# A change to a kernel

A Trainium2 kernel in raw Bass. Each change is traced through the code before it is run; then its result is given, and at the end why.

## The inputs

From the reference program:

~~~python
D_MODEL = 1024
BATCH = 1
SEQ = 512
DEPTH = 2
CHUNK = 64
Q_BLOCK = 128
EPS = 1e-6
SSD_HEAD_DIM = 64
SSD_WIDTH = D_MODEL // 2
SSD_HEADS = SSD_WIDTH // SSD_HEAD_DIM
SSD_GROUPS = 2
SSD_STATE = 64
CONV_WIDTH = 4
XBC_WIDTH = SSD_WIDTH + 2 * SSD_GROUPS * SSD_STATE
POOL_WINDOWS = (2, 4, 8, 16)
POOL_GROUPS = len(POOL_WINDOWS)
POOL_WIDTH = D_MODEL // 4
POOL_GROUP_DIM = POOL_WIDTH // POOL_GROUPS
SB_HEAD_DIM = 64
SB_WIDTH = D_MODEL // 4
SB_HEADS = SB_WIDTH // SB_HEAD_DIM
MIX_WIDTH = SSD_WIDTH + POOL_WIDTH + SB_WIDTH
IN_WIDTH = SSD_WIDTH + XBC_WIDTH + SSD_HEADS + POOL_WIDTH + 3 * SB_WIDTH
PEER_HEADS = 8
PEER_TOPK = 16
N_KEYS = 128
N_EXPERTS = N_KEYS * N_KEYS
PEER_QDIM = 256
PEER_HALF = PEER_QDIM // 2
PEER_BLOCK = 128
kernel_name = "hybrid_ssd_pool_stickbreak_peer"
_drawn_inputs = setup_inputs
def setup_inputs(seed: int = 0):
    key = jax.random.key(seed)
    ks = jax.random.split(key, 22)
    L, D = DEPTH, D_MODEL
    f32 = jnp.float32
    nrm = jax.random.normal
    dt0 = jnp.exp(jax.random.uniform(ks[9], (L, SSD_HEADS), f32,
                                     float(np.log(1e-3)), float(np.log(1e-1))))
    return {
        'x': nrm(ks[0], (BATCH, SEQ, D), f32),
        'c': nrm(ks[1], (BATCH, D), f32),
        'ada_w': nrm(ks[2], (L, D, 6 * D), f32) * (0.5 * D ** -0.5),
        'ada_b': nrm(ks[3], (L, 6 * D), f32) * 0.01,
        'mix_norm_g': 1.0 + 0.05 * nrm(ks[4], (L, D), f32),
        'ffn_norm_g': 1.0 + 0.05 * nrm(ks[5], (L, D), f32),
        'w_in': nrm(ks[6], (L, D, IN_WIDTH), f32) * D ** -0.5,
        'conv_w': nrm(ks[7], (L, CONV_WIDTH, XBC_WIDTH), f32) * CONV_WIDTH ** -0.5,
        'conv_b': nrm(ks[8], (L, XBC_WIDTH), f32) * 0.01,
        'dt_bias': dt0 + jnp.log(-jnp.expm1(-dt0)),
        'a_log': jnp.log(jax.random.uniform(ks[10], (L, SSD_HEADS), f32, 1.0, 16.0)),
        'd_skip': 1.0 + 0.05 * nrm(ks[11], (L, SSD_HEADS), f32),
        'ssd_norm_g': 1.0 + 0.05 * nrm(ks[12], (L, SSD_WIDTH), f32),
        'pool_w': nrm(ks[13], (L, POOL_GROUPS, POOL_GROUP_DIM, POOL_GROUP_DIM), f32) * POOL_GROUP_DIM ** -0.5,
        'pool_scale': 1.0 + 0.1 * nrm(ks[14], (L, POOL_WIDTH), f32),
        'w_out': nrm(ks[15], (L, MIX_WIDTH, D), f32) * MIX_WIDTH ** -0.5,
        'peer_wq': nrm(ks[16], (L, D, PEER_HEADS * PEER_QDIM), f32) * D ** -0.5,
        'peer_keys': nrm(ks[17], (L, PEER_HEADS, 2, N_KEYS, PEER_HALF), f32) * PEER_HALF ** -0.5,
        'peer_u': nrm(ks[18], (L, N_EXPERTS, D), f32) * D ** -0.5,
        'peer_v': nrm(ks[19], (L, N_EXPERTS, D), f32),
        'final_norm_g': 1.0 + 0.05 * nrm(ks[20], (D,), f32),
    }
def setup_inputs(seed=0):
    import zlib
    import numpy as np
    out = dict(_drawn_inputs(seed))
    spreads = {}
    factors = {'conv_b': 3.489}
    for name, (base, spread) in spreads.items():
        noise = np.random.default_rng([zlib.crc32(name.encode()), seed]).standard_normal(out[name].shape)
        drawn = base * np.exp(spread * noise) if base else spread * noise
        out[name] = jnp.asarray(drawn.astype(out[name].dtype))
    for name, factor in factors.items():
        out[name] = (out[name] * factor).astype(out[name].dtype)
    return out
~~~

## The kernel

This version passes the check below. Parts that the changes do not touch are left out, as marked.

~~~python
from contextlib import ExitStack
import concourse.bass as bass
from concourse import mybir
F32 = mybir.dt.float32
F32R = mybir.dt.float32r
U32 = mybir.dt.uint32
ALU = mybir.AluOpType
ACT = mybir.ActivationFunctionType
AX = mybir.AxisListType
P = 128
LAYERS = 2
D = 1024
KT = D // P
T = 512
# ... lines 15 to 21 left out
N_IN = 18
# ... lines 23 to 26 left out
N_KEYS = 128
OUT0 = N_IN
# ... lines 29 to 31 left out
STREAM = EV0 + N_KEYS
# ... lines 33 to 42 left out
FIRST_ADA = (0, 2, 1, 4, 3, 6, 5, 7)
assert sorted(FIRST_ADA) == list(range(KT))
# ... lines 45 to 71 left out
    if not GATE0 <= n < GATE1:
        return []
    i = n - GATE0
    first = i // 2 * 3 + i % 2
    return [q for q in ([first] if i % 2 == 0 else [first, first + 1]) if q < QUADS]
assert [q for n in range(N_KEYS) for q in quads_of(n)] == list(range(QUADS))
STORES = 4
STORE_KEYS = N_KEYS // STORES
def stores_of(n):
    return [(c, part) for c in range(GSTORED) for part in range(STORES)
            if (c + 1) * CHUNK_QUADS - 1 in quads_of(n - part)]
assert sum(len(stores_of(n)) for n in range(N_KEYS)) == GSTORED * STORES
RING = 5
UG = HK + EXTRA
GATHERS = 2 * UG
U_GATHERS = [0] * N_KEYS
for _n in range(GATHER0, GATE0):
    U_GATHERS[_n] = 2 if _n < GATHER0 + 4 else 1
for _n in range(GATE0, GATE1):
    U_GATHERS[_n] = 2 if len(quads_of(_n + 1)) < 2 or _n % GATE_LOOP == 0 or _n % 16 == 12 else 1
for _n in range(GATE1, N_KEYS - 1):
# ... lines 93 to 99 stand in the diff
          ("w_dt", KT * HEADS), ("pool_w", 2 * P)]
PCOL = {}
_c = 0
for _n, _w in PARAMS:
    PCOL[_n] = (_c, _w)
# ... lines 105 to 110 stand in the diff
Y_BANK = (3, 4, 5, 2)
ATT_BANK = (((2, 0), (3, 0), (4, 0), (3, 384)), ((5, 0), (6, 0), (7, 0), (6, 384)))
ATT_FROM = (2, 5)
ATT_OUT = (2, 2)
RHS_PARTS = 2 * KT + 1
HI_PARTS = 2 * KT + 5
SCORES = 5
OUT_PARTS = 12
class Steps:
    def __init__(self, eng, sem, settled=None):
        self.eng, self.sem, self.settled, self.n = eng, sem, settled, 0
    def settle(self):
        self.eng.sem_inc(self.settled, 1)
    def mark(self, ins):
        ins.then_inc(self.sem, 1)
        self.n += 1
        return self.n
    def link(self, ins):
        ins.then_inc(self.sem, 1)
        self.n += 1
        self.eng.wait_ge(self.sem, self.n)
def build(nc, xT, cT, final_g, adaw, wst, params, keysT, u_0, u_1, v_0, v_1, g_dram, a_dram, outT):
    u_rows, v_rows = (u_0, u_1), (v_0, v_1)
    ctx = ExitStack()
    with ctx:
# ... lines 136 to 160 left out
        hH = sb("hH", [P, KT, T], F32R)
        hL = sb("hL", [P, KT, T], F32R)
        w_raw = sb("w_raw", [P, RAWS, D])
        w_hi = [sb(f"w_hi{s}", [P, KT, P], F32R) for s in range(2)]
        w_lo = [sb(f"w_lo{s}", [P, KT, P], F32R) for s in range(2)]
# ... lines 166 to 196 left out
        pj = sb("pj", [P, N_IN, PJW], where=mixer)
# ... lines 198 to 237 left out
        sb("r_pad", [P, N_IN * PJW], where=router)
# ... lines 239 to 295 left out
        banks = ctx.enter_context(nc.psum_tensor("banks", [P, 8, T], F32))
        bank = [banks[:, i, :] for i in range(8)]
# ... lines 298 to 316 left out
        s_tile = sem("tile_done")
        s_taken = sem("tile_taken")
# ... lines 319 to 429 left out
        def _(sp):
# ... lines 431 to 434 left out
            def load_w(l, n):
                g = l * STREAM + n
# ... lines 437 to 464 left out
            for l in range(LAYERS):
                for n in range(0 if l > 0 else RAWS, STREAM):
# ... lines 467 to 483 left out
                    if EV0 + 6 <= n < STREAM - 2 and (n - EV0 + 2) % GROUP == 0:
# ... lines 485 to 494 left out
        def _(pool):
# ... lines 496 to 528 left out
            def lo(l, n):
                g = l * STREAM + n
                pool.wait_ge(s_tile, g - 1)
                pool.wait_ge(s_wh, g + 1)
                pool.tensor_tensor(w_lo[g % 2][:, :, :].rearrange("p a b -> p (a b)"), w_raw[:, g % RAWS, :],
                                   w_hi[g % 2][:, :, :].rearrange("p a b -> p (a b)").bitcast(F32),
                                   ALU.subtract).then_inc(s_wl, 1)
# ... lines 536 to 546 left out
            for l in range(LAYERS):
# ... lines 548 to 551 left out
                for n in range(POOL_LO0, POOL_LO1):
                    if n == POOL_LO0:
                        pool.wait_ge(s_wl, l * STREAM + n)
                    lo(l, n)
# ... lines 556 to 564 left out
        def _(act):
            steps = Steps(act, s_act)
            def hi(l, n):
                g = l * STREAM + n
                if g == LAYERS * STREAM:
                    return
                act.wait_ge(s_raw[g % RAWS], (g // RAWS + 1) * 16)
                if g >= 2:
                    act.wait_ge(s_tile, g - 1)
                nc.scalar.activation(w_hi[g % 2][:, :, :].rearrange("p a b -> p (a b)"), w_raw[:, g % RAWS, :],
                                     ACT.Copy).then_inc(s_wh, 1)
# ... lines 576 to 580 left out
            def norm_root(m):
                act.wait_ge(s_ssum, m + 1)
                seed_root(bank[3][:, 0:P], slice(0, P), eps_x, s_root)
            def root_table():
                nc.scalar.preload_act_table_set("natural_log_exp_and_others")
            def normed_hi(l, which):
                for k in range(KT):
                    act.wait_ge(s_nrm, l * 2 * KT + (which * KT + k + 1))
                    nc.scalar.activation(hH[:, k, :], h32[:, k, :], ACT.Identity,
                                         bias=mod[:, 3 * which, k:k + 1]).then_inc(s_hh, 1)
            def ada_rows(at, i):
                n = at * ADA_SETS + i
                act.wait_ge(s_adat, n * KT + KT)
                if n >= 2:
                    act.wait_ge(s_adam, n - 1)
                nc.scalar.activation(row_place(n), bank[ADA_BANK[at][i]][:, :], ACT.Copy).then_inc(s_arow, 1)
            act.wait_ge(s_cin, 16)
            nc.scalar.activation(tiny[:, 0, 0:KT], cond[:, :], ACT.Silu).then_inc(s_cond, 1)
            for l in range(LAYERS):
                root_table()
                for k in range(KT):
                    if l > 0:
                        act.wait_ge(s_x, (l - 1) * KT + k + 1)
# ... lines 604 to 615 stand in the diff
                normed_hi(l, 0)
                def conv_silu(j):
                    act.wait_ge(s_conv, l * CONVS + j + 1)
                    nc.scalar.activation(xbc[:, j, :], xbc[:, j, :], ACT.Silu).then_inc(s_xbc, 1)
                def seg_exp(tt):
                    for g in range(2):
                        act.wait_ge(s_seg, l * 8 + tt * 2 + g + 1)
                        nc.scalar.activation(seg[:, g, :], seg[:, g, :], ACT.Exp).then_inc(s_exp, 1)
                def att_exps(h):
                    act.wait_ge(s_zv, l * SCORES + h + 2)
                    if h >= 2:
                        act.wait_ge(s_nlk, l * 4 + h - 1)
                    else:
                        act.wait_ge(s_y, l * NT + NT)
                    steps.link(nc.scalar.activation(ez[h % 2][:, :], zs[h][:, :], ACT.Abs))
                    nc.scalar.activation(ez[h % 2][:, :], ez[h % 2][:, :], ACT.Exp, scale=-1.0).then_inc(s_ez, 1)
                def att_logs(h):
                    act.wait_ge(s_ez, l * 4 + h + 1)
                    nc.scalar.activation(ez[h % 2][:, :], ez[h % 2][:, :], ACT.Ln, bias=ones[:, 0:1]).then_inc(s_lg, 1)
                def tile_copy(n):
                    scale = HD ** -0.5 if n in (Q0, Q0 + PAIR) else 1.0
                    nc.scalar.activation(pj[:, n, PAD:PJW], bank[n % 2][:, :], ACT.Copy, scale=scale).then_inc(s_taken, 1)
                for n in range(N_IN - 1):
# ... lines 639 to 645 left out
                    hi(l, n + 2)
                    tile_copy(n)
                    if 1 <= n <= CONVS:
                        conv_silu(n - 1)
                    if n == 2:
                        act.wait_ge(s_dtg, l + 1)
                        nc.scalar.activation(dt_part, bank[4][:, :], ACT.Copy).then_inc(s_dtp, 1)
                    if n == 3:
                        act.wait_ge(s_dt1, l + 1)
                        nc.scalar.activation(tiny[:, 3, :], tiny[:, 2, :], ACT.Exp)
                        nc.scalar.activation(tiny[:, 4, 0:HEADS], pcol("a_log"), ACT.Exp).then_inc(s_dt2, 1)
                        act.wait_ge(s_dt3, l + 1)
                        nc.scalar.activation(tiny[:, 6, :], tiny[:, 5, :], ACT.Ln).then_inc(s_dt4, 1)
                    if l == 0 and n == KT + 1:
                        ada_rows(0, 1)
                    if n == Z0 + 4:
                        act.wait_ge(s_taken, l * TAKEN + Z0 + 4 + 2)
                        nc.scalar.activation(pj[:, Z0:Z0 + 4, PAD:PJW], pj[:, Z0:Z0 + 4, PAD:PJW], ACT.Silu).then_inc(s_zsi, 1)
                att_exps(0)
                att_exps(1)
                nc.scalar.preload_act_table_set("natural_log")
                att_logs(0)
# ... lines 668 to 676 stand in the diff
                seed_root(bank[1][:, 0:2 * P], slice(P, 3 * P), eps_y, s_yroot)
                act.wait_ge(s_pmv, l + 1)
                nc.scalar.activation(hH[:, 4:6, :], mixed[:, 4:6, :], ACT.Copy).then_inc(s_hh, 1)
                act.wait_ge(s_vt, l + 1)
                for j in range(2):
                    ins = nc.scalar.activation(v_tok[:, :, j * P:(j + 1) * P],
                                               bank[5 + j][:, :].rearrange("p (t c) -> p t c", t=NT), ACT.Copy)
                ins.then_inc(s_vtv, 1)
                def att_weights(h):
                    act.wait_ge(s_arg, l * 4 + h + 1)
                    nc.scalar.activation(arg[h % 2][:, :], arg[h % 2][:, :], ACT.Exp).then_inc(s_w, 1)
                for g in range(2):
                    act.wait_ge(s_ymix, l * 2 + g + 1)
                    nc.scalar.activation(hH[:, 2 * g:2 * g + 2, :], mixed[:, 2 * g:2 * g + 2, :], ACT.Copy).then_inc(s_hh, 1)
                att_weights(0)
                att_weights(1)
                att_exps(2)
                hi(l, OUT0 + 2)
                att_exps(3)
                nc.scalar.preload_act_table_set("natural_log")
                att_logs(2)
                att_logs(3)
                root_table()
                act.wait_ge(s_ayv, l * 2 + 1)
                nc.scalar.activation(hH[:, 6, :], mixed[:, 6, :], ACT.Copy).then_inc(s_hh, 1)
                hi(l, OUT0 + 3)
                att_weights(2)
                hi(l, OUT0 + 4)
                att_weights(3)
                hi(l, OUT0 + 5)
                act.wait_ge(s_ayv, l * 2 + 2)
                nc.scalar.activation(hH[:, 7, :], mixed[:, 7, :], ACT.Copy).then_inc(s_hh, 1)
                hi(l, OUT0 + 6)
                hi(l, OUT0 + 7)
                act.wait_ge(s_rhs, l * RHS_PARTS + KT + 1)
                for k in range(KT - 1):
                    act.wait_ge(s_taken, l * TAKEN + OUT0 + k + 3)
                    norm_square(k)
                    if k == 3:
# ... lines 716 to 723 stand in the diff
                    hi(l, WQ0 + n + 2)
                    act.wait_ge(s_sc, l * N_Q + n + 1)
                    nc.scalar.activation(qT[:, s, :], bank[s][:, :], ACT.Copy).then_inc(s_taken, 1)
                    if n == N_Q - 1:
                        nc.scalar.preload_act_table_set("gelu_and_others")
                    if l == 0 and n in (5, 9):
                        ada_rows(1, (n - 5) // 4)
                if l == 0:
                    ada_rows(1, 2)
                for n in range(N_KEYS):
                    for q in quads_of(n):
                        act.wait_ge(s_oh, l * QUADS + q + 1)
                        for t in range(QUAD):
                            oh = oneh[q % OH_SLOTS][:, 1, t, :]
                            ins = nc.scalar.activation(oh, oh, ACT.Copy, scale=idxT[:, 2, q * QUAD + t:q * QUAD + t + 1])
                        ins.then_inc(s_gh, 1)
                    hi(l, U0 + n + 2)
                    p = n // 2
                    if n % 2 == 0 and l * GROUPS + p // 2 > 0:
                        act.wait_ge(s_ast[p % 2], (l * GROUPS + p // 2) * 16)
                    nc.scalar.activation(act_out[:, p % 2, n % 2, :], bank[n % 2][:, 0:TD], ACT.Gelu).then_inc(s_taken, 1)
# ... lines 745 to 783 left out
                for b in range(N_KEYS):
# ... lines 785 to 787 left out
                    if b < N_KEYS - 1:
                        hi(l, EV0 + b + 2)
            root_table()
            for k in range(KT):
                act.wait_ge(s_x, (LAYERS - 1) * KT + k + 1)
                norm_square(k)
            norm_root(2 * LAYERS)
        @block.tensor
        def _(pe):
            mm = nc.tensor.matmul
            steps = Steps(pe, None, s_pset)
            def project(l, n, s, tokens=None):
                t = slice(0, T) if tokens is None else tokens
                pe.wait_ge(s_wh, l * STREAM + n + 1)
                pe.wait_ge(s_wl, l * STREAM + n + 1)
                pe.wait_ge(s_taken, l * TAKEN + n + 1)
                for k in range(KT):
                    for a, b in ((w_hi, hH), (w_hi, hL), (w_lo, hH)):
                        last = mm(bank[s][:, 0:t.stop - t.start], a[s][:, k, :], b[:, k, t],
                                  start=(k == 0 and a is w_hi and b is hH),
                                  stop=(k == KT - 1 and a is w_lo))
                last.then_inc(s_tile, 1)
            def project_pair(l, n, rhs):
# ... lines 811 to 825 stand in the diff
                        pe.wait_ge(s_sq, m * KT + k + 1)
                    elif k == 0:
                        pe.wait_ge(s_sq, m * KT + 4)
                    for j in range(NT):
                        last = mm(bank[3][32 * j:32 * j + 32, 0:P], ones[:, 0:32], h32[:, k, j * P:(j + 1) * P],
                                  start=(k == 0), stop=(k == KT - 1))
                last.then_inc(s_ssum, 1)
            def root_rows(out, c):
                for j in range(NT):
                    last = mm(out[:, j * P:(j + 1) * P], ident[:, 32 * j:32 * j + 1].broadcast_to([P, P]),
                              nrm[:, 2, c:c + P], start=True, stop=True)
                return last
            def norm_rows(m):
                pe.wait_ge(s_nroot, m + 1)
                root_rows(bank[2], 0).then_inc(s_rows, 1)
            pe.sem_inc(s_taken, 2)
            pe.sem_inc(s_scv, 2)
            pe.sem_inc(s_sc, 2)
            pe.sem_inc(s_gv, 2)
            pe.wait_ge(s_cond, 1)
            for l in range(LAYERS):
                def ada_chunk(at, c):
                    n = at * ADA_CHUNKS + c
                    i, k = c // KT, c % KT
                    if at == 0 and i >= 1 and k == 0:
                        pe.wait_ge(s_arow, i)
                    first, final = 0, KT - 1
                    if n < KT:
                        first, final = FIRST_ADA[0], FIRST_ADA[-1]
                    pe.wait_ge(*ada_sem(n))
                    for j in range(ADA_GROUPS):
                        last = mm(bank[ADA_BANK[at][i]][32 * j:32 * j + 32, :],
                                  tiny[:, 0, k:k + 1].broadcast_to([P, 32]),
                                  ada_place(n)[:, j * T:(j + 1) * T], start=(k == first), stop=(k == final))
                    last.then_inc(s_adat, 1)
                def modulation(at, i, b):
                    n = at * ADA_SETS + i
                    pe.wait_ge(s_arow, n + 1)
                    out = bank[b][:, i * 2 * KT:(i + 1) * 2 * KT].rearrange("p (j m) -> p m j", m=T // P)
                    for m in range(T // P):
                        ins = mm(out[:, m, :], row_place(n)[:, m * P:(m + 1) * P], ident[:, 0:P:P // ADA_GROUPS], start=True, stop=True)
                    ins.then_inc(s_adam, 1)
                if l == 0:
                    for c in FIRST_ADA[0:3]:
                        ada_chunk(0, c)
                    pe.wait_ge(s_const, 11)
                norm_groups(2 * l)
# ... lines 873 to 882 stand in the diff
                    ada_chunk(0, KT)
                dta = tiny[:, 7, :].rearrange("p (t h) -> p t h", t=NT)
                def dt_groups():
                    pe.wait_ge(s_h32, l + 1)
                    w_dt = PCOL["w_dt"][0]
                    for k in range(KT):
                        last = mm(bank[4][32 * (k % 4):32 * (k % 4) + 32, :],
                                  par[:, w_dt + k * HEADS:w_dt + k * HEADS + 32], h32[:, k, :],
                                  start=(k < 4), stop=(k >= 4))
                    last.then_inc(s_dtg, 1)
                def dt_tokens():
                    pe.wait_ge(s_dtp, l + 1)
                    if l == 0:
                        pe.wait_ge(s_const, 16)
                    for tt in range(NT):
                        last = mm(bank[4][:, tt * HEADS:(tt + 1) * HEADS], dt_part[:, tt * P:(tt + 1) * P], dt_sum,
                                  start=True, stop=True)
                    last.then_inc(s_dtm, 1)
                def decay_sums():
                    pe.wait_ge(s_dta, l + 1)
                    mm(bank[5][:, 64:96], tri_le[:, :], tiny[:, 7, :], start=True, stop=True)
                    mm(bank[5][:, 96:128], ones[:, :], tiny[:, 7, :], start=True, stop=True).then_inc(s_acs, 1)
# ... lines 905 to 917 left out
                def c_by_b():
# ... lines 919 to 921 left out
                    for g in range(2):
                        r = slice(64 * g, 64 * g + 64)
                        for tt in range(NT):
                            t = slice(tt * P, (tt + 1) * P)
                            last = mm(bank[5 - 2 * g][:, t], xbc[r, 4, t], xbc[r, 5, t], start=True, stop=True)
                        last.then_inc(s_cb, 1)
                def decay_rows(tt):
                    for g in range(2):
# ... lines 930 to 933 left out
                        for h in range(4):
                            last = mm(bank[2 if g == 0 else 6][:, h * P:(h + 1) * P],
# ... lines 936 to 938 left out
                def scan_step(tt):
# ... lines 940 to 944 left out
                    for g in range(2):
                        pe.wait_ge(s_sm, l * 8 + tt * 2 + g + 1)
                        for h in range(4):
                            hh = 4 * g + h
                            last = mm(bank[3][:, hh * HD:(hh + 1) * HD], smat[:, g, h * P:(h + 1) * P],
                                      xdt[:, tt, hh * HD:(hh + 1) * HD], start=True, stop=True)
                    if tt >= 1:
                        pe.wait_ge(s_st, l * 3 + tt)
                        for g in range(2):
                            r = slice(64 * g, 64 * g + 64)
                            last = mm(bank[4 + g][:, g * 256:(g + 1) * 256], xbc[r, 5, tt * P:(tt + 1) * P],
                                      state[r, :], start=True, stop=True)
                    if tt < NT - 1:
                        pe.wait_ge(s_xdd, l * 3 + tt + 1)
                        for g in range(2):
                            r = slice(64 * g, 64 * g + 64)
                            last = mm(bank[5][r, 0:256], b_tok[:, tt, r], xdd[:, g * 256:(g + 1) * 256],
# ... lines 962 to 971 left out
                def pool_mixed():
# ... lines 973 to 975 left out
                    for j in range(2):
                        last = mm(bank[2 + 4 * j][:, :], pw[:, j, :], pooled[:, j, :], start=True, stop=True)
                    last.then_inc(s_pm, 1)
                def score(h, i, b, o):
                    r = slice(64 * (h % 2), 64 * (h % 2) + 64)
                    j = h // 2 * PAIR
                    return mm(bank[b][:, o:o + W4[i]], pj[r, K0 + j, PAD + i * P:PAD + (i + 1) * P],
                              pj[r, Q0 + j, PAD + i * P:PJW], start=True, stop=True)
                for n in range(2, N_IN):
                    project(l, n, n % 2)
                    if l == 0 and n != KT + 1:
                        ada_chunk(0, KT + n - 1 if n <= KT else KT + n - 2)
# ... lines 988 to 1028 left out
                def att_scores():
                    pe.wait_ge(s_taken, l * TAKEN + N_IN + 2)
# ... lines 1031 to 1037 left out
                def att_sums(h, rows=range(NT)):
# ... lines 1039 to 1042 left out
                    for i in rows:
                        b, o = ATT_BANK[h % 2][i]
                        for j in range(i, NT):
                            last = mm(bank[b][:, o + (j - i) * P:o + W4[i]],
# ... lines 1047 to 1050 left out
                def att_out(p):
# ... lines 1052 to 1055 left out
                    for i in range(NT):
                        for h in range(2):
                            last = mm(bank[ATT_OUT[p]][64 * h:64 * h + 64, i * P:T],
# ... lines 1059 to 1062 left out
                def out_blocks(o, first, ks, t0):
                    for k in range(len(ks)):
                        b = o * len(ks) + k
                        t, c = OUT0 + t0 + b // KT, b % KT
                        if c == 0 or k == 0:
                            pe.wait_ge(s_wh, l * STREAM + t + 1)
                            pe.wait_ge(s_wl, l * STREAM + t + 1)
                        for a, r in ((w_hi, hH), (w_hi, hL), (w_lo, hH)):
                            last = mm(bank[o % 2][:, :], a[t % 2][:, c, :], r[:, ks[k], :],
                                      start=(k == 0 and a is w_hi and r is hH),
                                      stop=(k == len(ks) - 1 and a is w_lo))
                        if c == KT - 1:
                            last.then_inc(s_tile, 1)
# ... lines 1076 to 1096 left out
                pe.wait_ge(s_taken, l * TAKEN + N_IN + 2)
                for g in range(2):
                    for k in range(2):
                        for j in range(NT):
                            last = mm(bank[1][32 * j:32 * j + 32, g * P:(g + 1) * P], ones[:, 0:32],
# ... lines 1102 to 1134 left out
                if l == 0:
                    for c in range(2):
                        ada_chunk(1, c)
                norm_rows(2 * l + 1)
                if l == 0:
                    for c in range(2, GAP_ADA):
                        ada_chunk(1, c)
                pe.wait_ge(s_keys, (l + 1) * 16)
                def scores(n, s):
                    pe.wait_ge(s_taken, l * TAKEN + n + (WQ0 + 3))
                    pe.wait_ge(s_scv, l * N_Q + n + 1)
                    for tt in range(NT):
                        last = mm(bank[2 + s][:, tt * P:(tt + 1) * P], qT[:, s, tt * P:(tt + 1) * P],
# ... lines 1148 to 1150 left out
                for n in range(N_Q - 1):
# ... lines 1152 to 1154 left out
                    if l == 0:
                        for c in chunks_of(n):
                            ada_chunk(1, c)
# ... lines 1158 to 1172 left out
                def extra_rows():
                    pe.wait_ge(s_rt, l * (NT - 1) + 1)
                    mm(bank[3][:, 0:3 * HK], spread[0:32, :],
# ... lines 1176 to 1204 left out
                def gate_tiles(i, tiles):
                    for j in range(tiles):
                        u_tile(i * GATE_LOOP + (GATE0 + j), j % 2)
                        for u in quads_of(GATE0 + j):
# ... lines 1209 to 1211 left out
                            for t in range(QUAD):
                                last = mm(bank[2 + u % 2][:, t * P:(t + 1) * P], oneh[u % OH_SLOTS][:, 0, t, :],
# ... lines 1214 to 1218 left out
                for n in range(GATE0 + loops * GATE_LOOP, GATE1):
                    u_tile(n, n % 2)
                    for u in quads_of(n):
# ... lines 1222 to 1224 left out
                        for t in range(QUAD):
                            last = mm(bank[2 + u % 2][:, t * P:(t + 1) * P], oneh[u % OH_SLOTS][:, 0, t, :],
# ... lines 1227 to 1231 left out
                def v_block(b, j, first=False, final=False):
                    pe.wait_ge(s_wh, l * STREAM + b + (EV0 + 1))
                    pe.wait_ge(s_wl, l * STREAM + b + (EV0 + 1))
                    pe.wait_ge(s_coef, l * N_KEYS + b + 1)
                    for k in (2, 3, 4, 5, 6, 7, 0, 1) if first else range(KT):
                        if first and k < 2:
                            pe.wait_ge(s_taken, l * TAKEN + TAKEN + 1 + k)
                        for w, c in ((w_hi, c_hi), (w_hi, c_lo), (w_lo, c_hi)):
                            last = mm(bank[k][:, TG:T], w[j % 2][:, k, :], c[:, j, :],
                                      start=(first and w is w_hi and c is c_hi), stop=(final and w is w_lo))
                        if final:
                            if k == 0:
                                pe.wait_ge(s_gd, (l + 1) * GATHERS)
                            nc.tensor.transpose(bank[k][:, 0:P], vacc[:, k * P:(k + 1) * P], ident[:, :])
                            last = mm(bank[k][:, P:TG], vacc2[:, k * P:(k + 1) * P], token_of[:, :], start=True, stop=True)
                            if k < KT - 1:
                                last.then_inc(s_out, 1)
                    last.then_inc(s_tile, 1)
                pe.wait_ge(s_gv, l * QUADS + QUADS + 2)
                if l == 0:
                    pe.wait_ge(s_modr, 1)
                for j in range(GROUP):
                    v_block(j, j, first=(j == 0))
                with pe.Fori(1, GROUPS - 1) as g:
                    for j in range(GROUP):
                        v_block(g * GROUP + j, j)
                for j in range(GROUP):
                    v_block(N_KEYS - GROUP + j, j, final=(j == GROUP - 1))
            norm_groups(2 * LAYERS)
            norm_rows(2 * LAYERS)
        @block.vector
        def _(dve):
            steps = Steps(dve, s_dve, s_dset)
            link = steps.link
# ... lines 1266 to 1272 stand in the diff
                dve.wait_ge(s_wh, g + 1)
                v.tensor_tensor(w_lo[g % 2][:, :, :].rearrange("p a b -> p (a b)"), w_raw[:, g % RAWS, :],
                                w_hi[g % 2][:, :, :].rearrange("p a b -> p (a b)").bitcast(F32),
                                ALU.subtract).then_inc(s_wl, 1)
            def inv_root(psum, count, c):
                link(v.scalar_tensor_tensor(nrm[:, 3, c], nrm[:, 2, c], -0.5, nrm[:, 2, c], ALU.mult, ALU.mult))
                link(v.scalar_tensor_tensor(nrm[:, 3, c], psum, count * EPS, nrm[:, 3, c], ALU.add, ALU.mult))
                return v.scalar_tensor_tensor(nrm[:, 2, c], nrm[:, 3, c], 1.5, nrm[:, 2, c], ALU.add, ALU.mult)
            def normed(m):
                dve.wait_ge(s_root, m + 1)
                inv_root(bank[3][:, 0:P], D, slice(0, P)).then_inc(s_nroot, 1)
            def modulated(l, which):
                def scaled(k):
                    v.scalar_tensor_tensor(h32[:, k, :], x[:, k, :], gs[:, which, k:k + 1], bank[2][:, :],
                                           ALU.mult, ALU.mult).then_inc(s_nrm, 1)
                dve.wait_ge(s_rows, 2 * l + which + 1)
                scaled(0)
                scaled(1)
                for k in range(KT):
                    dve.wait_ge(s_hh, l * HI_PARTS + (which * (KT + 5) + k + 1))
                    v.scalar_tensor_tensor(hL[:, k, :], h32[:, k, :], mod[:, 3 * which, k:k + 1],
                                           hH[:, k, :].bitcast(F32), ALU.add, ALU.subtract).then_inc(s_rhs, 1)
# ... lines 1295 to 1301 left out
            v.reciprocal(inv_count[:, :, :], inv_count[:, :, :]).then_inc(s_const, 1)
            dve.wait_ge(s_const, 13)
            v.reduce_sum(dt_sum, ident[:, :].rearrange("p (j r) -> p r j", j=4)[:, 0:HEADS, :], AX.X).then_inc(s_const, 1)
            v.reduce_sum(slot_of[:, :], ident[:, :].rearrange("p (s j) -> p s j", s=PH), AX.X)
            v.reduce_sum(token_of[:, :], ident[:, :].rearrange("p (s j) -> p j s", s=PH), AX.X)
            v.memset(eps_x, D * EPS).then_inc(s_const, 1)
            v.memset(eps_y, 2 * P * EPS).then_inc(s_const, 1)
            v.memset(tiny[:, 15, 0:1], 0.0).then_inc(s_gate, 1)
            for l in range(LAYERS):
                dve.wait_ge(s_par, (l + 1) * 16)
                v.memset(pj[:, 0:CONVS, 0:PAD], 0.0)
                v.memset(pj[:, XP0:XP0 + 2, 0:PAD], 0.0)
                v.tensor_scalar(ssd_g, pcol("ssd_g"), (2.0 * P) ** 0.5, None, ALU.mult)
                if l == 0:
                    normed(0)
                    lo(0, 0)
                    lo(0, 1)
                    dve.wait_ge(s_adam, 1)
                m1 = mod[:, 0:2, :].rearrange("p a b -> p (a b)")
                sums = bank[4] if l == 0 else mod_raw
                link(v.tensor_tensor(m1, sums[:, 0:2 * KT], pcol("ada_b")[:, 0:2 * KT], ALU.add))
                link(v.scalar_tensor_tensor(gs[:, 0, :], mod[:, 1, :], 1.0, pcol("g_mix"), ALU.add, ALU.mult))
# ... lines 1324 to 1329 stand in the diff
                    ins = v.tensor_scalar(h32[:, k, :], h32[:, k, :], mod[:, 0, k:k + 1], None, ALU.add)
                ins.then_inc(s_h32, 1)
                q = lambda n: tiny[:, n, :]
                def conv(j):
                    dve.wait_ge(s_taken, l * TAKEN + (XS0 + j + 3))
                    src = lambda w: pj[:, XS0 + j, PAD - 3 + w:PJW - 3 + w]
                    link(v.tensor_scalar(xbc[:, j, :], src(0), cw[:, j, 0:1], pcol("conv_b")[:, j:j + 1],
                                         ALU.mult, ALU.add))
                    for w in (1, 2):
                        link(v.scalar_tensor_tensor(xbc[:, j, :], src(w), cw[:, j, w:w + 1], xbc[:, j, :],
                                                    ALU.mult, ALU.add))
                    v.scalar_tensor_tensor(xbc[:, j, :], src(3), cw[:, j, 3:4], xbc[:, j, :],
                                           ALU.mult, ALU.add).then_inc(s_conv, 1)
                def time_step_exp():
                    dve.wait_ge(s_dtm, l + 1)
                    bias = pcol("dt_bias").unsqueeze(1).broadcast_to([P, NT, HEADS])
                    link(v.tensor_tensor(q(1).rearrange("p (t h) -> p t h", t=NT),
                                         bank[4][:, 0:32].rearrange("p (t h) -> p t h", t=NT), bias, ALU.add))
                    v.scalar_tensor_tensor(q(2), q(1), -1.0, q(1), ALU.mult, ALU.min).then_inc(s_dt1, 1)
                    dve.wait_ge(s_dt2, l + 1)
                    v.tensor_scalar(q(5), q(3), 1.0, None, ALU.add).then_inc(s_dt3, 1)
                def time_step_log():
# ... lines 1352 to 1447 left out
                for n in range(N_IN):
# ... lines 1449 to 1483 left out
                    else:
                        lo(l, n + 2)
# ... lines 1486 to 1547 left out
                def mixed_low(part, a, b):
                    dve.wait_ge(s_hh, l * HI_PARTS + (KT + part))
                    return v.tensor_tensor(hL[:, a:b, :], mixed[:, a:b, :], hH[:, a:b, :].bitcast(F32), ALU.subtract)
                def out_part(k, n, in_tile, sem_out):
                    if in_tile:
                        dve.wait_ge(s_tile, l * STREAM + OUT0 + n)
# ... lines 1554 to 1570 left out
                lo(l, OUT0 + 1)
# ... lines 1572 to 1594 left out
                lo(l, OUT0 + 2)
                att_taken(0)
                att_keep(2)
                early_taken(2)
                att_keep(3)
                mixed_low(4, 6, 7)
                lo(l, OUT0 + 3)
                early_taken(3)
                att_arg(2)
                att_masked(2)
                lo(l, OUT0 + 4)
                early_taken(4)
                att_arg(3)
                att_masked(3)
                lo(l, OUT0 + 5)
                early_taken(5)
                early_taken(6)
                att_taken(1)
                mixed_low(5, 7, 8).then_inc(s_rhs, 1)
                lo(l, OUT0 + 6)
                early_taken(7)
                lo(l, OUT0 + 7)
# ... lines 1617 to 1624 stand in the diff
                                     ALU.add))
                v.tensor_copy(spread[:, :].rearrange("p (s j) -> p s j", s=PH),
                              ident[:, 0:EXTRA].unsqueeze(1).broadcast_to([P, PH, EXTRA]))
                v.tensor_copy(htok2[:, :].rearrange("p (k s j) -> p k s j", k=KT, s=PH),
                              h32[:, :, P:TG].unsqueeze(2).broadcast_to([P, KT, PH, EXTRA])).then_inc(s_hsh, 1)
                each = lambda f: [f(tt) for tt in range(NT)][-1]
                mark = steps.mark
                scored = lambda n, tt: bank[2 + n % 2][:, tt * P:(tt + 1) * P]
                rest = (sc2[:, :, :], cand2[:, 0:2, :].rearrange("p h (a b) -> p (h a) b", a=2))
                def index_rows(n):
                    return v.tensor_copy(topi[:, :, n:n + 1, :].rearrange("p t a k -> p t (a k)"), i16[:, n % 2, :, :])
                listed = 0
                lo(l, WQ0 + 2)
                for n in range(N_Q + 1):
                    first = second = 0
                    if n < N_Q - 1:
                        lo(l, WQ0 + n + 3)
                    if n < N_Q:
                        dve.wait_ge(s_sc, l * N_Q + n + 3)
                        steps.settle()
                        first = mark(each(lambda tt: v.max(topv[:, tt, n, 0:8], scored(n, tt))))
                    if n >= 2:
# ... lines 1647 to 1771 left out
                dve.wait_ge(s_wl, l * STREAM + POOL_LO1)
                for n in range(GATHER0, N_KEYS):
# ... lines 1774 to 1784 left out
                    lo(l, U0 + n + 2)
# ... lines 1786 to 1791 left out
                k = 0
                for b in range(N_KEYS):
                    if b + 2 < N_KEYS:
                        coefs(b + 2)
                    if b == 0:
                        dve.wait_ge(s_ga, l + 1)
                        link(v.tensor_tensor(gcoef[:, :], gcoef[:, :], ggate[:, :], ALU.mult))
                    for _ in range(V_GATHERS[b]):
                        gather_v(k)
                        k += 1
                    if b + 2 < N_KEYS:
                        coef_low(b + 2)
                    if b < N_KEYS - 2:
                        lo(l, EV0 + b + 2)
                assert k == UG
                for k in range(KT):
                    if k < KT - 1:
                        dve.wait_ge(s_out, l * (KT - 1) + k + 1)
                    else:
                        dve.wait_ge(s_tile, l * STREAM + STREAM)
                    v.scalar_tensor_tensor(x[:, k, :], bank[k][:, :], mod[:, 5, k:k + 1], x[:, k, :],
                                           ALU.mult, ALU.add).then_inc(s_x, 1)
# ... lines 1814 to 1820 stand in the diff
            dve.wait_ge(s_rows, 2 * LAYERS + 1)
            for k in range(KT):
                v.scalar_tensor_tensor(x[:, k, :], x[:, k, :], fin_g[:, k:k + 1], bank[2][:, :],
                                       ALU.mult, ALU.mult).then_inc(s_fin, 1)
def kernel(**inputs):
    import numpy as np
    import concourse.bacc as bacc
    from concourse.bass_utils import run_bass_kernel_spmd
    a = {k: np.asarray(v) for k, v in inputs.items()}
    L = LAYERS
    def cols(v, n=KT):
        return v.reshape(L, n, P).transpose(0, 2, 1)
    def tiles(w):
        return w.reshape(L, KT, P, -1, P).transpose(0, 3, 2, 1, 4)
    w_in = a["w_in"]
    dt0 = 1280
    z_end, xp_end = 4 * P, dt0 + HEADS + 2 * P
    head_cols = lambda part, j: w_in[:, :, xp_end + part * 2 * P + j * P:xp_end + part * 2 * P + (j + 1) * P]
    w_cols = np.concatenate([w_in[:, :, z_end:dt0], w_in[:, :, dt0 + HEADS:xp_end], w_in[:, :, :z_end],
                             head_cols(0, 0), head_cols(1, 0), head_cols(2, 0), head_cols(2, 1),
                             head_cols(0, 1), head_cols(1, 1)], axis=2)
    blocks = a["w_out"].reshape(L, KT, P, KT, P).transpose(0, 3, 1, 2, 4)
# ... lines 1843 to 1848 left out
    stream = np.concatenate([tiles(w_cols), out_tiles(range(0, EARLY_K)), out_tiles(range(EARLY_K, KT)), tiles(a["peer_wq"]), u, ev],
                            axis=1).reshape(L, STREAM, P, D)
# ... lines 1851 to 1882 left out
~~~

## The check

Each version is built for the chip and then run in the instruction-level simulator with its race detector on. The run must end, and the outputs must be finite and agree with the reference within bounds. A version can fail by a data race, a semaphore race, a deadlock, NaN or inf, wrong values, a read of memory that it has not written, or a refusal by the build. The simulator fills memory that was never written with NaN and refuses most reads of bytes that still belong to an earlier tile. The race detector takes semaphore waits and drains, with what follows from them, as order. Queue order serves between TensorE's matmuls and transposes, except in the row-tile case below; on another engine it does not order a compute instruction's write after an earlier compute instruction's read, whatever the distance. It also counts as data races, when nothing orders them, two engines on one PSUM bank and 32-partition quadrant, reads included; two matmuls from different row tiles of one tiling mode into one bank and quadrant; and two Pool instructions in which different Q7 cores both read or both write the same 16 partitions, the cores being counted from each operand's start partition. A wait on an engine's compute instruction covers its earlier compute instructions. Most reads of SBUF or PSUM bytes last written under another tensor's name are refused, padding included.

## Change 1, to the kernel above

~~~diff
--- before.py
+++ after.py
@@ -93,7 +93,7 @@
     U_GATHERS[_n] = 2 if _n % 3 == 2 else 1
 U_GATHERS[GATHER0] += UG - sum(U_GATHERS)
 assert sum(U_GATHERS) == UG and U_GATHERS[N_KEYS - 1] == 0, sum(U_GATHERS)
-V_GATHERS = [0] + [2 if _b % 7 == 2 else 1 for _b in range(1, N_KEYS - 1)] + [0]
+V_GATHERS = [0] + [2 if _b % 8 == 3 or _b % 64 == 34 else 1 for _b in range(1, N_KEYS - 1)] + [0]
 assert sum(V_GATHERS) == UG
 PARAMS = [("ada_b", 48), ("g_mix", KT), ("g_ffn", KT), ("conv_w", 24), ("conv_b", 6), ("ssd_g", 4),
           ("pool_scale", 2), ("d_skip", 4), ("dt_bias", HEADS), ("a_log", HEADS),
@@ -105,6 +105,7 @@
     _c += _w
 NPAR = _c
 GAP_ADA = 5
+PAIR_K = 5
 def chunks_of(n):
     return [GAP_ADA + 2 * n, GAP_ADA + 2 * n + 1] if n < 4 else [n + 9]
 assert [c for n in range(N_Q - 1) for c in chunks_of(n)] == list(range(GAP_ADA, ADA_CHUNKS))
@@ -604,12 +605,12 @@
                     elif k % (KT // 2) == 0:
                         act.wait_ge(s_in[k // (KT // 2)], 16)
                     norm_square(k)
-                if l > 0:
-                    hi(l, 1)
                 if l == 0:
                     act.wait_ge(s_const, 16)
                 norm_root(2 * l)
-                if l == 0:
+                if l > 0:
+                    hi(l, 1)
+                else:
                     hi(0, 0)
                     ada_rows(0, 0)
                     hi(0, 1)
@@ -668,9 +669,10 @@
                 att_logs(1)
                 act.wait_ge(s_ygv, l * 4 + 4)
                 nc.scalar.activation(y_tok[:, :, :], xbc[:, 0:4, :], ACT.Square).then_inc(s_ysq, 1)
+                act.wait_ge(s_tile, l * STREAM + N_IN)
+                tile_copy(N_IN - 1)
                 root_table()
                 hi(l, OUT0 + 1)
-                tile_copy(N_IN - 1)
                 if l == 0:
                     ada_rows(0, 2)
                 act.wait_ge(s_yss, l + 1)
@@ -716,8 +718,8 @@
                         hi(l, WQ0)
                 act.wait_ge(s_taken, l * TAKEN + WQ0 + 2)
                 norm_square(KT - 1)
+                norm_root(2 * l + 1)
                 hi(l, WQ0 + 1)
-                norm_root(2 * l + 1)
                 normed_hi(l, 1)
                 for n in range(N_Q):
                     s = n % 2
@@ -811,15 +813,15 @@
                 pe.wait_ge(s_wh, l * STREAM + n + 2)
                 pe.wait_ge(s_wl, l * STREAM + n + 2)
                 pe.wait_ge(s_taken, l * TAKEN + n + 2)
-                for k in range(KT):
+                both = [(k, s) for k in range(PAIR_K) for s in range(2)]
+                for k, s in both + [(k, s) for s in range(2) for k in range(PAIR_K, KT)]:
                     pe.wait_ge(s_rhs, rhs + k + 1)
-                    for s in range(2):
-                        for a, b in ((w_hi, hH), (w_hi, hL), (w_lo, hH)):
-                            last = mm(bank[s][:, :], a[s][:, k, :], b[:, k, :],
-                                      start=(k == 0 and a is w_hi and b is hH),
-                                      stop=(k == KT - 1 and a is w_lo))
-                        if k == KT - 1:
-                            last.then_inc(s_tile, 1)
+                    for a, b in ((w_hi, hH), (w_hi, hL), (w_lo, hH)):
+                        last = mm(bank[s][:, :], a[s][:, k, :], b[:, k, :],
+                                  start=(k == 0 and a is w_hi and b is hH),
+                                  stop=(k == KT - 1 and a is w_lo))
+                    if k == KT - 1:
+                        last.then_inc(s_tile, 1)
             def norm_groups(m):
                 for k in range(KT):
                     if k >= 4:
@@ -873,10 +875,11 @@
                 if l == 0:
                     ada_chunk(0, FIRST_ADA[3])
                 if l == 0:
-                    for c in FIRST_ADA[4:]:
+                    for c in FIRST_ADA[4:7]:
                         ada_chunk(0, c)
                 norm_rows(2 * l)
                 if l == 0:
+                    ada_chunk(0, FIRST_ADA[7])
                     modulation(0, 0, 4)
                 project_pair(l, 0, l * RHS_PARTS)
                 if l == 0:
@@ -1266,7 +1269,7 @@
             v = nc.vector
             def lo(l, n):
                 g = l * STREAM + n
-                if g == LAYERS * STREAM or g == LAYERS * STREAM + 1:
+                if g == LAYERS * STREAM:
                     return
                 if g >= 2:
                     dve.wait_ge(s_tile, g - 1)
@@ -1324,6 +1327,7 @@
                 link(v.tensor_scalar(gs[:, 0, :], gs[:, 0, :], float(D) ** 0.5, None, ALU.mult))
                 if l > 0:
                     normed(2 * l)
+                    lo(l, 1)
                 modulated(l, 0)
                 dve.wait_ge(s_rhs, l * RHS_PARTS + KT)
                 for k in range(KT):
@@ -1617,8 +1621,8 @@
                 for k in range(N_OUT):
                     late_taken(k)
                 lo(l, WQ0)
+                normed(2 * l + 1)
                 lo(l, WQ0 + 1)
-                normed(2 * l + 1)
                 modulated(l, 1)
                 dve.wait_ge(s_rhs, l * RHS_PARTS + RHS_PARTS)
                 link(v.tensor_tensor(h32[:, :, 0:TG], h32[:, :, 0:TG], mod[:, 3, :].unsqueeze(2).broadcast_to([P, KT, TG]),
@@ -1814,7 +1818,6 @@
                 dve.wait_ge(s_x, (l + 1) * KT)
                 v.memset(tiny[:, 15, 0:1], 0.0).then_inc(s_gate, 1)
                 lo(l, STREAM)
-                lo(l, STREAM + 1)
             dve.wait_ge(s_fgin, 16)
             link(v.tensor_scalar(fin_g[:, :], fin_g[:, :], float(D) ** 0.5, None, ALU.mult))
             normed(2 * LAYERS)
~~~

### Trace

Step 1. Hunks in order.
- `V_GATHERS`: which `b` takes two `gather_v` calls.
- `PAIR_K = 5`: new constant.
- ACT layer start: for l > 0, `hi(l, 1)` moves behind `norm_root(2 * l)`; touches `w_hi[1]`, `s_wh`, `s_root`.
- ACT: `tile_copy(N_IN - 1)` (bank 1, `pj`, `s_taken`) moves ahead of `root_table` and `hi(l, OUT0 + 1)`, with a new `s_tile` wait.
- ACT: `norm_root(2 * l + 1)` goes before `hi(l, WQ0 + 1)`.
- PE `project_pair`: k 0-4 interleaved over banks 0 and 1, then k 5-7 for bank 0, then for bank 1.
- PE: the last first-set ada chunk goes after `norm_rows(0)`.
- DVE `lo`: guard for `LAYERS * STREAM + 1` dropped.
- DVE: `lo(l, 1)` after `normed(2 * l)` for l > 0, and `lo(l, STREAM + 1)` removed.
- DVE: `normed(2 * l + 1)` before `lo(l, WQ0 + 1)`.

Step 2. Does `assert sum(V_GATHERS) == UG` hold? The old rule doubles b = 2, 9, ..., 121, which is 18 values; 126 + 18 = 144 = UG. The new rule doubles 3, 11, ..., 123 (16 values), plus 34 and 98. Both of the latter are 2 mod 8, so there is no overlap. The sum is again 144, and `assert k == UG` holds. Calls run k = 0 at b = 1, k = 1 at b = 2, k = 2 and 3 at b = 3, with the last at b = 126. The `gcoef` product at b = 0 is linked before k = 0. The body of `gather_v` is left out, but it is called with the same k sequence, and PE's `s_gd` wait sits in the final block b = 127.

Step 3. Does `project_pair` break accumulation? The order is (0,0), (0,1), ..., (4,0), (4,1), (5,0), (6,0), (7,0), (5,1), (6,1), (7,1). Each bank gets `start` once, at its k = 0 with `w_hi`, `hH`, and `stop` at k = 7. The banks differ, so neither start clears the other's bits. `s_rhs` waits climb to rhs+8, then rhs+6 passes at once. `s_tile` rises once after (7,0) and once after (7,1).

Can `hi(l, 2)` overwrite weights still being read? It waits `s_tile >= 1` (layer 0), when bank 0's last matmul has finished. It writes `w_hi[0]`, while the remaining matmuls read `a[1]`. `tile_copy(0)` reads bank 0 while PE writes bank 1, a different bank. `hi(l, 3)` waits for 2, which closes the second slot. The WQ pair has the same shape: the first `qT` copy follows `hi(l, WQ0 + 2)`, hence bank 0's completion.

Step 4. Could moving `hi(l, 1)` and `lo(l, 1)` form a cycle? With l = 1, ACT runs `norm_square` x8, then `norm_root(2)` waits `s_ssum >= 3`. PE gives that from `norm_groups(2)`, which needs `s_sq` but no weights. ACT raises `s_root`, then `hi(1, 1)` raises `s_wh` to STREAM+2. DVE's `normed(2)` waits `s_root >= 3`, raises `s_nroot`, then `lo` waits `s_tile >= STREAM` and `s_wh >= STREAM + 2`. PE goes through `norm_rows(2)` and only then needs `s_wl >= STREAM + 2` in `project_pair`. DVE reaches `modulated` after `lo`. No link closes back.

Step 5. What did the removed `lo(l, STREAM + 1)` wait cover? Its `s_wh >= STREAM + 2` placed DVE's layer-start writes after ACT's next-layer squares. Those writes are `pj` padding, `ssd_g`, `mod[:, 0:2]` and `gs`. In the printed part, next-layer ACT work ahead of `normed_hi` is squares, the root and weight halves. The last V-block ACT work is behind `s_coef` 127+1, PE's block and `dve.wait_ge(s_tile, l * STREAM + STREAM)`, and `lo(l, STREAM)` still waits `s_wh >= STREAM + 1`. The body of `norm_square` is left out; PE sums `h32`, which DVE next writes only after `s_rows`. `w_lo[1]`'s last readers are covered by `s_tile >= STREAM`.

Is the guard still needed? Last-layer calls reach at most STREAM, that is g = `LAYERS * STREAM`, which returns. `lo(1, 1)` is a real tile, giving one `s_wl` increment as before.

Step 6. Does later release of `w_raw` slot (STREAM+1) % RAWS block SP? DVE now waits `s_par >= 32` before this `lo`. If SP issued layer 1's parameters behind a load needing that slot, it would hang. The parameter load and `load_w`'s waits are left out, so this stays an unproved risk.

Step 7. Does `tile_copy(17)` still read finished data? It used to sit behind `hi(l, OUT0 + 1)`, which waits `s_tile >= g - 1 = l * STREAM + 18`. The new line waits `l * STREAM + N_IN`, the same 18. Tile 17's weights came from `hi(l, 17)` at n = 15, so PE can finish it. Copy is filler in every table set, as "ScalarE: Activation LUTs" says, so running it before `root_table` is legal. `hi(l, OUT0 + 1)` keeps its own waits, and `seed_root` on bank 1 stays behind `s_yss`.

Step 8. Can `norm_root(2l+1)` go before `hi(l, WQ0 + 1)`? The skipped waits are `s_raw` and `s_tile >= WQ0`. `norm_root` waits `s_ssum`, incremented by a PE matmul after all output tiles, so it covers that PE progress. DVE's `lo(l, WQ0)` needs `hi(l, WQ0)`, issued around square 3. Then `normed` needs `s_root`, now earlier, and `lo(l, WQ0 + 1)` needs `s_wh` next. PE needs the WQ weights only after `norm_rows`. The `inv_root` chain keeps its links; `modulated` overwrites `h32` only after `s_rows`, after PE's sums.

Step 9. Layer 0 ada: the order is 0, 2, 1, 4, 3, 6, 5, then `norm_rows(0)`, then 7. Does the delay close a loop? `norm_rows` needs `s_nroot` 1, which needs `s_root` 1; ACT runs `norm_root(0)` before `ada_rows(0, 0)`. Then chunk 7 makes `s_adat` 8, `ada_rows` gives `s_arow` 1, and `modulation` follows. DVE's `lo(0, 1)` waits `hi(0, 1)`, after `ada_rows`, but `s_nroot` was raised earlier. No cycle is printed.

Does `norm_rows` wipe the open group? It starts bank 2. `ADA_BANK` is left out, but had the first set used bank 2, the passing order would have let `norm_rows` write it with no wait for ACT's `ada_rows` read, a race. So it is another bank, and the group's bits survive. Start stays at chunk 0 and stop at chunk 7.

Could chunk 7's source be overwritten now? The consumer of `s_rows`, `modulated`, runs on DVE after `s_adam >= 1`, which follows chunk 7 and `modulation`. `hi(0, 0)` and `lo(0, 0)` never waited on these chunks, so their relation is unchanged. Whether an SP load that `norm_root` or `s_par` needs hangs on `s_adat` 8 is not printed.

Step 10. No certain fault appears. The riskiest new access is ACT's earlier read of bank 1 in `tile_copy(N_IN - 1)`, closed by `act.wait_ge(s_tile, l * STREAM + N_IN)`. The riskiest order is the later `lo(l, 1)`, whose printed chain has no cycle; what remains is a hang through SP's unseen load order. The forecast is that the version will pass.

Verdict before the run: it passes the check (chance of passing: 87 in 100).

### Result

The version passed the check.

## Why change 1 passed

A near version failed with a data race:

~~~text
PsumBankConflict: PSUM bank conflict (core 0): Activation READ(banks) and the earlier PE WRITE(banks) both use PSUM bank 1, partitions 0-31, and nothing orders them: the earlier instruction is PE instruction #708 and engine Activation is only synchronized with PE instructions through #684.
Prior Instruction I-10502 :  PE Matmult out=[dt.float32@banks_set+512:[[4096, 128], [1, 512]]] in=[dt.float32r@hH_set+3584:[[4096, 128], [1, 512]], dt.float32r@w_lo1_set+896:[[1024, 128], [1, 128]]] start_tensor_calc=False stop_tensor_calc=True tile_size=(128, 128) tile_position=(0, 0)  update:S[tile_done]++1
[cut]
~~~

From that version to this one:

~~~diff
--- before.py
+++ after.py
@@ -670,4 +670,5 @@
                 act.wait_ge(s_ygv, l * 4 + 4)
                 nc.scalar.activation(y_tok[:, :, :], xbc[:, 0:4, :], ACT.Square).then_inc(s_ysq, 1)
+                act.wait_ge(s_tile, l * STREAM + N_IN)
                 tile_copy(N_IN - 1)
                 root_table()
~~~

The fragile place is the last input tile. `project` puts tile 17 in bank 1 and raises `s_tile` on its final matmul.

Before the change, `tile_copy(N_IN - 1)` followed `hi(l, OUT0 + 1)`, where g = l * STREAM + 19. Its `act.wait_ge(s_tile, g - 1)` asked for l * STREAM + 18 and so also ordered the copy. Moving the copy ahead loses that order. ACT's previous `hi`, `hi(l, 18)` at n = 16, waits only for 17, which is tile 16's end.

The near version lacks just `act.wait_ge(s_tile, l * STREAM + N_IN)`. Its message shows an Activation read of bank 1 against PE #708, which reads `w_lo1` and `hH` at k = 7 and updates `tile_done`. ACT is ordered only through #684, which is 24 instructions earlier: 8 k-steps of 3 matmuls, exactly one tile. The restored wait asks for N_IN = 18 increments and closes the pair.

The deciding rule comes from the message and the PSUM page: two engines on one bank and quadrant need an order between them. The page adds that the chip raises `PSUM_COLLISION` and does not stall.

The other moves show no cycle in the printed lines. In `project_pair` each bank keeps one start, one stop and one `s_tile` increment.

The trace in hindsight. The forecast was right. Step 7 decided it: it equated the new wait with the old one in `hi(l, OUT0 + 1)`, both at l * STREAM + 18, and step 10 named this copy as the riskiest access. The near version's race is on that very read. Step 6 left SP's load order open, and step 9 left open a load that might hang on `s_adat` 8; the pass settles both for the simulator, as it does the left-out `gather_v` and `norm_square` bodies in steps 2 and 5. Step 8 placed `norm_groups(2 * l + 1)` after all output tiles from lines that are left out. What a chip does was not run.

To carry over. When a PSUM read is moved ahead of a weight-split helper on the same engine, compute which `s_tile` value the helper's wait supplied, and check that the read still has a wait for its own tile's last matmul.
